# A change to a kernel

A Trainium2 kernel in raw Bass. Each change is traced through the code before it is run; then its result is given, and at the end why.

## The inputs

From the reference program:

~~~python
D_MODEL = 1024
BATCH = 1
SEQ = 512
DEPTH = 1
CHUNK = 64
Q_BLOCK = 128
A_HEADS = 8
A_HEAD_DIM = 64
A_WIDTH = A_HEADS * A_HEAD_DIM
B_HEADS = 8
B_Q_RANK = 256
B_KV_RANK = 128
B_NOPE = 64
B_ROPE = 32
B_V_DIM = 64
B_WIDTH = B_HEADS * B_V_DIM
ROPE_BASE = 10000.0
FFN_HIDDEN = 2816
NORM_EPS = 1e-6
NEG_INF = -1e30
IN_SIZES = (A_WIDTH, A_WIDTH, A_WIDTH, A_HEADS, B_Q_RANK, B_KV_RANK, B_ROPE, D_MODEL, D_MODEL)
IN_WIDTH = 3 * A_WIDTH + A_HEADS + B_Q_RANK + B_KV_RANK + B_ROPE + 2 * D_MODEL
NSA_HEADS = 16
NSA_KV_GROUPS = 2
NSA_HEADS_PER_GROUP = NSA_HEADS // NSA_KV_GROUPS
NSA_HEAD_DIM = 64
CMP_BLOCK = 32
CMP_STRIDE = 16
CMP_HIDDEN = 256
SLC_BLOCK = 64
SLC_TOPN = 16
WINDOW = 512
ROPE_THETA = 500000.0
ROPE_DIM = NSA_HEAD_DIM // 4
FORCED_SCORE = 1.0e4
RET_HEADS = 8
RET_KEY_DIM = 64
RET_VAL_DIM = 128
RET_CHUNK = 128
RET_ROPE_THETA = 10000.0
D_FF = 2816
EPS = 1e-6
GN_EPS = 1e-5
NEG_INF_2 = -1e30
NSA_Q_W = NSA_HEADS * NSA_HEAD_DIM
D_IN = sum(IN_WIDTHS)
def setup_inputs(seed=0):
    out = dict(first_inputs(seed))
    for name, value in second_inputs(seed + 1).items():
        if name != "x":
            out[name + "_2"] = value
    return out
def setup_inputs(seed=0):
    import zlib
    import numpy as np
    out = dict(_drawn_inputs(seed))
    spreads = {}
    factors = {'q_a_norm_g': 8.0,
     'kv_a_norm_g': 6.924,
     'b_gate': 8.0,
     'ffn1_norm_2': 5.867,
     'mix_norm_2': 4.389,
     'cmp_pos_emb_2': 52.201,
     'ret_gn_gain_2': 23.613,
     'ffn2_norm_2': 20.52,
     'final_norm_2': 22.416}
    for name, (base, spread) in spreads.items():
        noise = np.random.default_rng([zlib.crc32(name.encode()), seed]).standard_normal(out[name].shape)
        drawn = base * np.exp(spread * noise) if base else spread * noise
        out[name] = __import__('jax').numpy.asarray(drawn.astype(out[name].dtype))
    for name, factor in factors.items():
        out[name] = (out[name] * factor).astype(out[name].dtype)
    return out
~~~

## The kernel

This version passes the check below. Parts that the changes do not touch are left out, as marked.

~~~python
from contextlib import ExitStack
import numpy as np
import concourse.bass as bass
from concourse import mybir
P = 128
D = 1024
S = 512
KT = D // P
TB = S // P
FF = 2816
FT = FF // P
RING = 4
# ... lines 13 to 43 left out
COLS = {}
# ... lines 45 to 52 left out
def build_program(nc, stream, xt, cols, tables, rows, decays, pos, w2, out):
    top = ExitStack()
    with top:
# ... lines 56 to 70 left out
        ident = sb("ident", [P, P], F32, 88 * K)
        ones = sb("ones", [P, P], F32, 88 * K + 512)
        col = sb("col", [P, P], F32, 89 * K)
# ... lines 74 to 76 left out
        norm_r = sb("norm_r", [P, S], F32, 96 * K)
# ... lines 78 to 99 left out
        banks = [top.enter_context(nc.psum_tensor(f"bank{b}", [P, S], F32)) for b in range(8)]
# ... lines 101 to 113 left out
        def high_part(act, ring, slot, at=slice(0, CW)):
# ... lines 115 to 117 left out
        def low_part(dve, ring, slot, at=slice(0, CW)):
# ... lines 119 to 133 left out
        def mm3(to, a_hi, a_lo, b_hi, b_lo, start=True, stop=True):
            nc.tensor.matmul(to, a_hi, b_hi, start=start, stop=False, skip_group_check=True)
            nc.tensor.matmul(to, a_hi, b_lo, start=False, stop=False, skip_group_check=True)
            return nc.tensor.matmul(to, a_lo, b_hi, start=False, stop=stop, skip_group_check=True)
        def mm2(to, both, first, second, start=True, stop=True):
            nc.tensor.matmul(to, both, first, start=start, stop=False, skip_group_check=True)
            return nc.tensor.matmul(to, both, second, start=False, stop=stop, skip_group_check=True)
        def tile_chunk(slot, to, b_hi, b_lo, at=0, tiles=KT, normed=None):
# ... lines 142 to 148 left out
        norm_sems = {k: sem(f"norm_{k}") for k in ("squared", "summed", "root", "recip", "scaled", "hi", "lo", "low", "added")}
# ... lines 150 to 155 left out
        def scaled_parts(gain):
# ... lines 157 to 165 left out
            def dve_part(dve):
                for k in range(KT):
                    if k >= 4:
                        dve.wait_ge(m["lo"], b["lo"] + k - 3)
                    nc.vector.scalar_tensor_tensor(squares[:, k % 4, :], x[:, k, :], col[:, gain + k:gain + k + 1],
                                                   norm_r[:], ALU.mult, ALU.mult).then_inc(m["scaled"], 1)
# ... lines 172 to 176 left out
                    nc.gpsimd.tensor_tensor(xn_lo[:, k, :], squares[:, k % 4, :], xn_hi[:, k, :],
                                            ALU.subtract).then_inc(m["lo"], 1)
            return act_part, dve_part, pool_part, (m["hi"], b["hi"]), (m["lo"], b["lo"])
        gains_made = sem("gains_made")
        def joint_gains(dve):
            fin, ffn = (col[:, COLS[n]:COLS[n] + KT] for n in ("fin1", "ffn1"))
            weights = col[:, COLS["weights"]:COLS["weights"] + KT]
            nc.vector.tensor_tensor(col[:, COLS["gains"]:COLS["gains"] + KT], fin, ffn, ALU.mult).then_inc(gains_made, 1)
            nc.vector.tensor_tensor(weights, fin, fin, ALU.mult).then_inc(gains_made, 1)
            dve.wait_ge(gains_made, 2)
            nc.vector.tensor_scalar(weights, weights, EPS, None, ALU.add).then_inc(gains_made, 1)
        def joint_root(act):
            act.wait_ge(gains_made, 3)
            weights = col[:, COLS["weights"]:COLS["weights"] + KT]
            nc.scalar.activation(weights, weights, ACT.Sqrt).then_inc(gains_made, 1)
        ffn_sems = {k: sem(f"ffn_{k}") for k in ("scaled", "silu", "product", "hi", "lo", "x", "done")}
        fin_sems = {k: sem(f"fin_{k}") for k in ("square", "added", "summed", "root", "scaled")}
        fin_out = sem("fin_out")
        fin_r = sb("fin_r", [P, S], F32, A0 + 96 * K)
        joint_sq = sb("joint_sq", [P, S], F32, A0 + 42 * K)
        xg_hi = sb("xg_hi", [P, KT, S], F32R, A0 + 16 * K)
# ... lines 198 to 203 stand in the diff
        C1, C3, C2, C4 = range(4)
        S2, S1, S3, S4 = range(4)
        S_AT = ((0, 0), (1, 1), (1, 0), (0, 1))
        S_ORDER = (S1, S2, S4, S3)
        SUM_OF = {S1: 1, S3: 2, S2: 3, S4: 4}
        XZY = ((0, 1, 2), (4, 5, 6))
        assert BODIES == KT
        s_first = sb("s_first", [P, 2, 2, HT * P], F32, A0 + 20 * K)
        s_holes = [sb(f"s_holes{g}", [P, HT, S], F32, (56 + 16 * g) * K) for g in range(2)]
        sp_parts = []
        def next_chunk(sp, n, pairs=0):
            sp.wait_ge(split_lo, 2 * pairs + (n - 1))
            sp.dma_start(w_raw[:, n % 2, :], stream[2 * pairs + n]).then_inc(loaded[n % 2], 16)
        def feed_forward(name, factor, gain, source_done, banks_free, joint=None, closing=None, opened=None):
            first_in, first_down = FIRST[f"{name}_in"], FIRST[f"{name}_down"]
            s, m, f = ffn_sems, norm_sems, fin_sems
            nb = count_up(squared=KT, summed=1, root=1, recip=1, hi=KT, low=KT, added=KT - 1, lo=2)
            first_one, b = ffns[0] == 0, FT * ffns[0]
            x_before, done_before = KT * ffns[0], (KT - 1) * ffns[0]
            ffns[0] += 1
            N_IN, N_DOWN = 4, 4
# ... lines 225 to 270 left out
            lb = count_up(squared=KT, added=KT - 3, summed=1, root=1, recip=1) if closing or opened else None
            ob = count_up(hi=KT, low=KT) if opened else None
            last_bank = banks[2] if opened else banks[0]
            def pe_part(pe):
                slots = []
                for j in range(2):
# ... lines 277 to 280 left out
                    for k in range(KT):
                        pe.wait_ge(m["hi"], nb["hi"] + max(k + 1, banks_free))
                        w = slice(k * P, (k + 1) * P)
                        nc.tensor.matmul(banks[j][:], w_hi[:, slots[j], w], xn_hi[:, k, :], start=k == 0, stop=False,
                                         skip_group_check=True)
                        nc.tensor.matmul(banks[j][:], w_lo[:, slots[j], w], xn_hi[:, k, :], start=False, stop=False,
                                         skip_group_check=True)
                for j in range(2):
                    for k in range(KT):
                        pe.wait_ge(m["low"], nb["low"] + k + 1)
                        last = nc.tensor.matmul(banks[j][:], w_hi[:, slots[j], k * P:(k + 1) * P], xn_lo[:, k, :],
                                                start=False, stop=k == KT - 1, skip_group_check=True)
# ... lines 293 to 297 left out
                for k in range(KT):
                    if k == KT - 2:
                        pe.wait_ge(m["added"], nb["added"] + KT - 1)
                        nc.tensor.matmul(banks[7][:], ones[:], total_sq, start=True, stop=True,
                                         skip_group_check=True).then_inc(m["summed"], 1)
# ... lines 303 to 347 left out
                def down(j, k, start, stop, i=0, n=0):
                    pe.wait_ge(s["lo"], k + (b + 3))
                    slot = ready(pe, first_down, j, i, n)
                    for o in (range(KT) if stop else DOWN_ORDER):
                        if start and o in (0, 4):
                            pe.wait_ge(s["product"], b + FT + 1 + o // 4)
                        if joint and start and o == 7:
                            pe.wait_ge(f["root"], 1)
# ... lines 356 to 361 left out
                if joint:
                    pe.wait_ge(f["added"], KT)
                    nc.tensor.matmul(banks[7][:], ones[:], fin_r[:], start=True, stop=True).then_inc(f["summed"], 1)
# ... lines 365 to 369 left out
                if not lb:
# ... lines 371 to 376 left out
                    slots[j] = ready(pe, first_down, j)
                for o in range(KT):
                    w = slice(o * P, (o + 1) * P)
                    for j in (FT - 2, FT - 1):
                        end = mm3(banks[o][:], w_hi[:, slots[j], w], w_lo[:, slots[j], w], down_hi[:, j % 4, :],
                                  down_lo[:, j % 4, :], False, j == FT - 1)
                        if o == KT - 1:
                            end.then_inc(used, 1)
                    if o < KT - 1:
                        end.then_inc(s["done"], 1)
                if closing:
                    last_scale(pe)
            last_root, last_recip = small[:, 4:4 + TB], small[:, 8:8 + TB]
            def last_scale(pe):
                pe.wait_ge(s["x"], x_before + 1)
                pe.wait_ge(m["added"], lb["added"] + KT - 2)
                pe.wait_ge(m["squared"], lb["squared"] + KT)
                for tb in range(TB):
                    at = slice(tb * P, (tb + 1) * P)
                    nc.tensor.matmul(banks[0][:, tb:tb + 1], total_sq[:, at], ones[:, 0:1], start=True, stop=False,
                                     skip_group_check=True)
# ... lines 398 to 409 stand in the diff
                nc.tensor.matmul(last_bank[:], ones[:], total_sq, start=True, stop=False, skip_group_check=True)
                for k in (KT - 2, KT - 1):
                    pe.wait_ge(m["squared"], lb["squared"] + k + 1)
                    end = nc.tensor.matmul(last_bank[:], ones[:], squares[:, k % 4, :], start=False, stop=k == KT - 1,
                                           skip_group_check=True)
                end.then_inc(m["summed"], 1)
            def act_part(act):
                if joint:
                    act.wait_ge(gains_made, 4)
                for k in range(KT):
                    act.wait_ge(source_done[0], source_done[1] + k)
                    nc.scalar.activation(xn_hi[:, k, :], x[:, k, :], ACT.Identity,
                                         scale=col[:, gain + k:gain + k + 1]).then_inc(m["hi"], 1)
                ahead(high_part, act, first_in, 0)
                for k in range(KT):
                    if k == 2:
                        ahead(high_part, act, first_in, 1)
                    if k >= 4:
                        act.wait_ge(m["added"], nb["added"] + max(k - 4, 1))
                    weight = COLS["weights"] + k
                    nc.scalar.activation(squares[:, k % 4, :], x[:, k, :], ACT.Square,
                                         scale=col[:, weight:weight + 1] if joint else 1.0).then_inc(m["squared"], 1)
                ahead(high_part, act, first_in, 2)
                ahead(high_part, act, first_in, 3)
                for k in range(KT):
                    nc.scalar.activation(scaled_x[:, k, :], x[:, k, :], ACT.Identity,
                                         scale=col[:, gain + k:gain + k + 1]).then_inc(c["gate"], 1)
                act.wait_ge(m["summed"], nb["summed"] + 1)
                nc.scalar.activation(norm_r[:], banks[7][:], ACT.Sqrt,
                                     bias=col[:, COLS["eps2" if joint else "eps"]:COLS["eps2" if joint else "eps"] + 1],
                                     scale=1.0 / D).then_inc(m["root"], 1)
# ... lines 441 to 457 left out
                def snap(n, bank):
                    nc.scalar.activation(snaps[:, n], banks[bank][:, 0:H], ACT.Copy).then_inc(c["gate"], 1)
# ... lines 460 to 490 left out
                for t in range(PLAIN):
# ... lines 492 to 502 left out
                    if joint and t == PLAIN - 1:
                        nc.scalar.activation(fin_r[:], x[:, 0, :], ACT.Square).then_inc(f["added"], 1)
# ... lines 505 to 511 left out
                if joint:
                    act.wait_ge(f["summed"], 1)
                    nc.scalar.activation(fin_r[:], banks[7][:], ACT.Sqrt, bias=col[:, COLS["eps"]:COLS["eps"] + 1],
                                         scale=1.0 / D).then_inc(f["root"], 1)
                with act.Fori(0, FT // 4) as i:
                    for j in range(4):
                        ahead(high_part, act, first_down, j, i, N_DOWN)
                        down_high(j + 2, i * 4 + (j + 2))
                last_of_stream(act, high_part)
                if lb:
                    eps = col[:, COLS["eps"]:COLS["eps"] + 1]
                    nc.scalar.activation(small[:, 0:1], eps, ACT.Sqrt)
                    for k in range(KT):
                        act.wait_ge(s["x"], x_before + k + 1)
                        if k >= 4:
                            act.wait_ge(m["added"], lb["added"] + max(k - 4, 1))
                        nc.scalar.activation(squares[:, k % 4, :], x[:, k, :], ACT.Square).then_inc(m["squared"], 1)
                        if opened:
                            nc.scalar.activation(xg_hi[:, k, :], x[:, k, :], ACT.Identity,
                                                 scale=col[:, opened + k:opened + k + 1]).then_inc(m["hi"], 1)
                    if opened:
                        ahead(high_part, act, FIRST["b2_cmp"], 0)
# ... lines 534 to 539 stand in the diff
                        ahead(part, eng, first_down, j, i, N_DOWN)
            def last_of_stream(eng, part):
                for j in range(FT // 4 * 4, FT):
                    ahead(part, eng, first_down, j)
            def dve_part(dve):
                if first_one:
                    dve.sem_inc(s["product"], 2)
                for k in range(KT):
                    dve.wait_ge(m["hi"], nb["hi"] + k + 1)
                    nc.vector.scalar_tensor_tensor(xn_lo[:, k, :], x[:, k, :], col[:, gain + k:gain + k + 1],
                                                   xn_hi[:, k, :], ALU.mult, ALU.subtract).then_inc(m["low"], 1)
                for j in range(4):
                    ahead(low_part, dve, first_in, j)
                dve.wait_ge(m["root"], nb["root"] + 1)
                nc.vector.reciprocal(norm_r[:], norm_r[:]).then_inc(m["recip"], 1)
                dve.wait_ge(m["recip"], nb["recip"] + 1)
                def normed(to, bank, count):
                    nc.vector.tensor_tensor(to, banks[bank][:], norm_r[:], ALU.mult).then_inc(s["scaled"], 1)
                def gated(to, t, scaled, silus):
                    dve.wait_ge(s["scaled"], scaled)
                    dve.wait_ge(s["silu"], silus)
# ... lines 561 to 568 left out
                def joined(to, bank, n):
                    nc.vector.tensor_tensor(to, banks[bank][:, 0:H], snaps[:, n], ALU.add).then_inc(c["gated"], 1)
                def seven(i, q, more):
# ... lines 572 to 589 left out
                    nc.vector.tensor_tensor(silu[q][:], silu[q][:], norm_r[:], ALU.mult).then_inc(s["scaled"], 1)
                    nc.vector.tensor_tensor(h_tile(i, q, 1), h_tile(i, q, 1), norm_r[:, H:S], ALU.mult)
# ... lines 592 to 594 left out
                    nc.vector.tensor_tensor(h_tile(i, q, 0), banks[x_bank][:, 0:H], norm_r[:, 0:H], ALU.mult
                                            ).then_inc(s["scaled"], 1)
                    gated(h_tile(i, q), q, 4 * i + (2 * (b + PLAIN + q) + 2), 2 * i + (b + PLAIN + q + 1))
                    if joint and q == 1 and more:
                        dve.wait_ge(f["square"], i + 1)
                        dve.wait_ge(f["added"], i + 1)
                        nc.vector.tensor_tensor(fin_r[:], banks[3][:], fin_r[:], ALU.add).then_inc(f["added"], 1)
# ... lines 602 to 631 left out
                if joint:
                    dve.wait_ge(f["root"], 1)
                    nc.vector.reciprocal(fin_r[:], fin_r[:]).then_inc(f["root"], 1)
                    dve.wait_ge(f["root"], 2)
                    for k in range(KT):
                        at = joint + k
                        nc.vector.scalar_tensor_tensor(x[:, k, :], x[:, k, :], col[:, at:at + 1], fin_r[:], ALU.mult,
# ... lines 639 to 641 left out
                for k in range(KT):
                    if k < KT - 1:
                        dve.wait_ge(s["done"], done_before + k + 1)
                    else:
                        finished(dve, first_down, FT - 1)
                    nc.vector.scalar_tensor_tensor(x[:, k, :], banks[k][:], factor, x[:, k, :],
                                                   ALU.mult, ALU.add).then_inc(s["x"], 1)
                    if lb and 2 <= k < KT - 1:
                        squares_to(dve, k - 1)
                if opened:
                    for k in range(KT):
                        dve.wait_ge(m["hi"], ob["hi"] + k + 1)
                        nc.vector.scalar_tensor_tensor(xg_lo[:, k, :], x[:, k, :], col[:, opened + k:opened + k + 1],
                                                       xg_hi[:, k, :], ALU.mult, ALU.subtract).then_inc(m["low"], 1)
                    ahead(low_part, dve, FIRST["b2_cmp"], 0)
                if opened:
                    dve.wait_ge(m["root"], lb["root"] + 1)
                    nc.vector.reciprocal(norm_r[:], norm_r[:]).then_inc(m["recip"], 1)
                    dve.wait_ge(m["recip"], lb["recip"] + 1)
                if closing:
                    squares_to(dve, KT - 2)
# ... lines 663 to 673 stand in the diff
                dve.wait_ge(m["squared"], lb["squared"] + k + 1)
                if k > 1:
                    dve.wait_ge(m["added"], lb["added"] + k - 1)
                nc.vector.tensor_tensor(total_sq, squares[:, 0, :] if k == 1 else total_sq, squares[:, k % 4, :],
                                        ALU.add).then_inc(m["added"], 1)
            def pool_part(pool):
                if first_one:
                    pool.sem_inc(s["lo"], 2)
                pool.wait_ge(m["low"], nb["low"] + KT)
                for k in range(1, KT):
                    pool.wait_ge(m["squared"], nb["squared"] + k + 1)
                    if k > 1:
                        pool.wait_ge(m["added"], nb["added"] + k - 1)
                    nc.gpsimd.tensor_tensor(total_sq, squares[:, 0, :] if k == 1 else total_sq, squares[:, k % 4, :],
                                            ALU.add).then_inc(m["added"], 1)
                def sums(i, q):
                    pool.wait_ge(raw_in[q], 32 * i + (raw_loaded + 32))
                    a11, a12, a21, a22 = (raw_of(n, i, q) for n in (S2, S4, S3, S1))
                    nc.gpsimd.tensor_tensor(a22, a21, a22, ALU.add).then_inc(c["sum"], 1)
                    nc.gpsimd.tensor_tensor(a21, a11, a21, ALU.subtract).then_inc(c["sum"], 1)
                    pool.wait_ge(c["sum"], summed(i, q, 2))
# ... lines 695 to 701 left out
                pool.wait_ge(m["added"], nb["added"] + KT - 1)
                nc.gpsimd.tensor_tensor(t1, b12, b11, ALU.subtract).then_inc(c["sum"], 1)
                nc.gpsimd.tensor_tensor(t3, b22, b12, ALU.subtract).then_inc(c["sum"], 1)
                pool.wait_ge(c["sum"], c0["sum"] + 2)
                nc.gpsimd.tensor_tensor(t2, b22, t1, ALU.subtract).then_inc(c["sum"], 1)
                pool.wait_ge(c["sum"], c0["sum"] + 3)
                nc.gpsimd.tensor_tensor(t4, b21, t2, ALU.subtract).then_inc(c["sum"], 1)
                pool.wait_ge(c["sum"], c0["sum"] + 4)
                for i in range(2):
                    for q in range(2):
                        sums(i, q)
                with pool.Fori(2, BODIES) as i:
                    for q in range(2):
                        sums(i, q)
                def down_low(j, k):
                    pool.wait_ge(s["hi"], k + (b + 1))
                    nc.gpsimd.tensor_tensor(down_lo[:, j % 4, :], h[:, bass.ds(k * S, S)], down_hi[:, j % 4, :],
                                            ALU.subtract).then_inc(s["lo"], 1)
                for j in range(2):
                    down_low(j, j)
                finished(pool, first_in, 2 * FT - 1)
# ... lines 723 to 728 stand in the diff
                if odd:
                    next_chunk(sp, first_chunk)
                with sp.Fori((first_chunk + odd) // 2, at // 2) as i:
                    for n in range(2):
                        next_chunk(sp, n, i)
                if at % 2:
                    next_chunk(sp, at - 1)
                sp.wait_ge(m["added"], nb["added"] + KT - 1)
                raw_to(sp, 0, 0)
                for n in range(2):
                    next_chunk(sp, at + n)
                sp.wait_ge(c["sum"], c0["sum"] + 4)
                raw_to(sp, 0, 1)
                for n in range(2, 4):
                    next_chunk(sp, at + n)
                sp.wait_ge(c["lo"], part_made("lo", 0, 0, 4))
                raw_to(sp, 1, 0)
                with sp.Fori(1, BODIES - 1) as i:
                    for n in range(2):
                        next_chunk(sp, at + n, 2 * i)
                    sp.wait_ge(c["lo"], part_made("lo", i - 1, 1, 4))
# ... lines 750 to 763 left out
            recip_done = (m["recip"], lb["recip"] + 1) if lb else None
# ... lines 765 to 833 left out
        def attention(q_raw, k_raw, v_raw, y_tile, scale, latent, fg):
# ... lines 835 to 841 left out
            def score(pe, h):
# ... lines 843 to 846 left out
                for place_of, qb in enumerate(SCORE_ORDER):
# ... lines 848 to 851 left out
                    else:
                        mm2(score_bank(qb), q_both[:, at], k_own[h % 2][:, 0:n], k_mixed[:, 0:n], True, False)
                        last = nc.tensor.matmul(score_bank(qb)[:, qb * P:n], ident_r[:], tri_r[:], start=False,
                                                stop=True, skip_group_check=True)
                    last.then_inc(s["scored"], 1)
            def units_pe(pe, turns_free=None):
                def turn(h, kb):
                    at_least(pe, s["lo"], 4 * h + kb - 1, z["lo"])
                    for qb in range(kb, TB):
                        if kb == 0:
                            pe.wait_ge(s["scaled"], 4 * h + qb + 1 + z["scaled"])
                        last = nc.tensor.transpose(banks[4 + kb % 2][:, (qb - kb) * P:(qb - kb + 1) * P],
                                                   prob[:, h % 2, OFF[qb] + kb * P:OFF[qb] + (kb + 1) * P], ident[:])
# ... lines 865 to 936 left out
            def exps(act, h, blocks):
                act.wait_ge(s["negated"], h + 1 + z["negated"])
                for qb in blocks:
                    at = prob[:, h % 2, scores_rows(qb)]
                    n = 4 * (h % 2) + qb
                    nc.scalar.activation(at, at, ACT.Exp, bias=neg_top[:, n:n + 1], scale=scale,
# ... lines 943 to 977 left out
            def biased(dve, h):
# ... lines 979 to 990 left out
                nc.vector.tensor_scalar(neg_top[:, n:n + 4], top_s[:, n:n + 4], -scale, None,
# ... lines 992 to 1000 left out
                    nc.vector.tensor_scalar(at, at, inverse[:, n:n + 1], None, ALU.mult).then_inc(s["scaled"], 1)
            def units_dve(dve, between):
                for h in range(HEADS1):
# ... lines 1004 to 1021 left out
                    nc.vector.tensor_tensor(gate_out[:, h % 2, :], banks[3][:], norm_r[:], ALU.mult).then_inc(s["cleared"], 1)
# ... lines 1023 to 1036 left out
        def mixer1():
# ... lines 1038 to 1040 left out
            nb = count_up(squared=KT, summed=1, root=1, recip=1, hi=KT, low=KT, added=KT - 1)
            total_sq = hid[:]
            b = count_up(squared=3, summed=2, root=2, recip=2, scaled=3, hi=3, lo=3)
# ... lines 1044 to 1056 left out
            def pe_part(pe):
                pair_by_parts(pe, fq, (banks[0], banks[1]), xn_hi, xn_lo, (m["hi"], nb["hi"]), (m["low"], nb["low"]))
                for j in range(2, 8):
# ... lines 1060 to 1062 left out
                    for k in range(KT):
                        if j == 3 and k == KT // 2:
                            pe.wait_ge(m["added"], nb["added"] + KT - 1)
                            nc.tensor.matmul(banks[7][:], ones[:], total_sq, start=True, stop=True,
                                             skip_group_check=True).then_inc(m["summed"], 1)
# ... lines 1068 to 1077 left out
                pe.wait_ge(m["recip"], nb["recip"] + 1)
                for tb in range(TB):
                    last = nc.tensor.transpose(banks[7][:, tb:tb + 1], norm_r[0:1, tb * P:(tb + 1) * P], ident[0:1, 0:1])
# ... lines 1081 to 1084 left out
                def cumulated():
                    for tb in range(TB):
                        for n, part in enumerate((lft_hi, lft_lo)):
                            last = nc.tensor.matmul(banks[3][0:8, tb * P:S], part[:, 8 * tb:8 * tb + 8], cumul[:, 0:S - tb * P],
                                                    start=tb == 0 and n == 0, stop=tb == TB - 1 and n == 1,
                                                    skip_group_check=True)
                    last.then_inc(a["lft_t"], 1)
                pe.wait_ge(a["token"], 2)
                for j in range(4):
                    slot = ready(pe, fv, j)
                    for t in range(2):
                        if j == 2 and t == 1:
# ... lines 1097 to 1099 left out
                            for k in range(3):
                                last = nc.tensor.matmul(banks[1 + k // 2][:], ones[:], c_sq[:, k, :], start=k != 1, stop=k != 0)
                                if k:
                                    last.then_inc(m["summed"], 1)
                        if j == 3 and t == 0:
                            pe.wait_ge(m["root"], b["root"] + 2)
# ... lines 1106 to 1109 left out
                        for tb in range(TB):
                            at = slice(tb * P, (tb + 1) * P)
                            last = mm3(banks[4 + tb][:], xn_hi[:, k, at], xn_lo[:, k, at], w_hi[:, slot, w],
                                       w_lo[:, slot, w], k == 0, k == KT - 1)
                    last.then_inc(used, 1)
                    if j == 1:
                        pe.wait_ge(a["c"], 3)
                        pe.wait_ge(a["f_dve"], 4)
                        for tb in range(TB):
                            last = nc.tensor.transpose(banks[3][:, 8 * tb:8 * tb + 8],
                                                       forget[0:8, 0, tb * P:(tb + 1) * P], ident[0:8, 0:8])
# ... lines 1121 to 1124 left out
                for j in range(4):
# ... lines 1126 to 1149 left out
                    if j == 2:
                        for tb in range(TB):
                            pe.wait_ge(a["mk"], tb + 1)
                            at = slice(tb * P, (tb + 1) * P)
                            last = mm3(banks[4 + tb][:], c_hi[:, 2, at], c_lo[:, 2, at], w_hi[:, slot, 0:S],
                                       w_lo[:, slot, 0:S])
                            last.then_inc(a["ready"] if tb < 3 else used, 1)
# ... lines 1157 to 1163 left out
            def act_part(act):
                for k in range(KT):
# ... lines 1166 to 1169 left out
                    nc.scalar.activation(xn_hi[:, k, :], x[:, k, :], ACT.Identity,
                                         scale=col[:, COLS["mix1"] + k:COLS["mix1"] + k + 1]).then_inc(m["hi"], 1)
# ... lines 1172 to 1180 left out
                nc.scalar.activation(norm_r[:], banks[7][:], ACT.Sqrt, bias=col[:, COLS["eps"]:COLS["eps"] + 1],
                                     scale=1.0 / D).then_inc(m["root"], 1)
# ... lines 1183 to 1193 left out
                nc.scalar.activation(forget[0:8, 3, :], forget[0:8, 2, :], ACT.Ln,
                                     bias=col[0:8, COLS["one"]:COLS["one"] + 1]).then_inc(a["f_act"], 1)
# ... lines 1196 to 1210 left out
                for n, width in enumerate((256, 128)):
                    act.wait_ge(m["summed"], b["summed"] + n + 1)
                    nc.scalar.activation(c_r[:, n, :], banks[1 + n][:], ACT.Sqrt, bias=col[:, COLS["eps"]:COLS["eps"] + 1],
                                         scale=1.0 / width).then_inc(m["root"], 1)
# ... lines 1215 to 1257 left out
            def dve_part(dve):
# ... lines 1259 to 1264 left out
                for k in range(KT):
# ... lines 1266 to 1269 left out
                    nc.vector.scalar_tensor_tensor(xn_lo[:, k, :], x[:, k, :], col[:, gain:gain + 1], xn_hi[:, k, :],
# ... lines 1271 to 1274 left out
                dve.wait_ge(m["root"], nb["root"] + 1)
                nc.vector.reciprocal(norm_r[:], norm_r[:]).then_inc(m["recip"], 1)
                dve.wait_ge(m["recip"], nb["recip"] + 1)
                dve.wait_ge(consts_in, 80)
                for j in range(8):
# ... lines 1280 to 1282 left out
                    nc.vector.tensor_tensor(qk_raw[:, j, :], banks[j % 7][:], norm_r[:], ALU.mult).then_inc(a["qk"], 1)
                    if j == 2:
                        dve.wait_ge(a["pos"], 16)
                        step(nc.vector.tensor_copy(rope_s[r, :], rope_i[r, :]))
                        step(nc.vector.tensor_scalar(rope_s[r, :], rope_s[r, :], col[r, COLS["freq"]:COLS["freq"] + 1], None,
# ... lines 1288 to 1296 left out
                for j in range(3):
                    ahead(low_part, dve, fc, j)
                    finished(dve, fc, j)
                    nc.vector.tensor_tensor(y1[:, 4 + j, :], banks[1 + j][:], norm_r[:], ALU.mult).then_inc(a["c"], 1)
# ... lines 1301 to 1309 left out
                nc.vector.tensor_tensor(forget[0:8, 0, :], banks[0][0:8, :], norm_r[0:8, :], ALU.mult
                                        ).then_inc(a["f_dve"], 1)
                nc.vector.tensor_tensor(y1[64:P, 7, :], banks[0][64:P, :], norm_r[64:P, :], ALU.mult).then_inc(a["fk"], 1)
                dve.wait_ge(a["f_dve"], 1)
                nc.vector.tensor_scalar(forget[0:8, 0, :], forget[0:8, 0, :], col[0:8, COLS["bf"]:COLS["bf"] + 1], None,
# ... lines 1315 to 1324 left out
                step(nc.vector.tensor_scalar(rope_s[r, :], rope_s[r, :], col[r, COLS["sgn"]:COLS["sgn"] + 1], None,
# ... lines 1326 to 1339 left out
                for tb in range(TB):
                    nc.vector.tensor_scalar(v_raw[:, tb, :], banks[4 + tb][:], r_token[:, tb:tb + 1], None, ALU.mult
                                            ).then_inc(a["v"], 1)
                a_scaled(dve, 0)
                def between_a(dve, h):
                    if h == 0:
                        dve.wait_ge(a["cum"], 16)
                    if h in (1, 2):
                        dve.wait_ge(m["root"], b["root"] + h)
                        nc.vector.reciprocal(c_r[:, h - 1, :], c_r[:, h - 1, :]).then_inc(m["recip"], 1)
                    if h == 3:
                        dve.wait_ge(m["recip"], b["recip"] + 2)
                        for k in range(3):
                            nc.vector.scalar_tensor_tensor(y1[:, 4 + k, :], y1[:, 4 + k, :], col[:, C_GAINS[k]:C_GAINS[k] + 1],
# ... lines 1354 to 1364 left out
                for tb in range(TB):
                    made(dve, 2, tb, 4, 10)
                    nc.vector.tensor_copy(mv[:, tb, :], banks[4 + tb][:]).then_inc(a["mv"], 1)
# ... lines 1368 to 1375 left out
            def pool_part(pool):
# ... lines 1377 to 1390 left out
                nc.gpsimd.tensor_copy(ident_r[:], ident[:]).then_inc(s["mask"], 1)
# ... lines 1392 to 1470 left out
        def merge_one():
# ... lines 1472 to 1505 left out
            def act_part(act):
# ... lines 1507 to 1512 left out
                for T in range(KT):
                    ahead(high_part, act, fm, T)
                    act.wait_ge(gates_in[(0, 1, 0, 0, 1, 1, 0, 0)[T]], (16, 16, 32, 32, 32, 32, 48, 48)[T])
                    for g in range(2):
                        at = COLS["bgate"] + g * KT + T
                        nc.scalar.activation(m1_temp(T, g), m1_temp(T, g), ACT.Sigmoid, bias=col[:, at:at + 1]
# ... lines 1519 to 1629 left out
        def mixer2(n_mix2, x_done, last_sum, recip_done, opened):
# ... lines 1631 to 1649 left out
            def cmp_pe(pe):
                slots = []
                for j in range(2):
                    slots.append(ready(pe, fc, j))
                    for k in range(KT):
# ... lines 1655 to 1657 left out
                        nc.tensor.matmul(banks[j][:], w_hi[:, slots[j], w], xg_hi[:, k, :], start=k == 0, stop=False,
                                         skip_group_check=True)
                        nc.tensor.matmul(banks[j][:], w_lo[:, slots[j], w], xg_hi[:, k, :], start=False, stop=False,
                                         skip_group_check=True)
                    if j == 0:
                        last_sum(pe)
                for j in range(2):
                    for k in range(KT):
                        if j == 0:
                            pe.wait_ge(norm_sems["low"], opened["low"] + k + 1)
                        last = nc.tensor.matmul(banks[j][:], w_hi[:, slots[j], k * P:(k + 1) * P], xg_lo[:, k, :],
                                                start=False, stop=k == KT - 1, skip_group_check=True)
# ... lines 1670 to 1678 left out
            def cmp_dve(dve):
                dve.wait_ge(*recip_done)
                for kv in range(2):
                    finished(dve, fc, kv)
                    nc.vector.tensor_tensor(ck[:, 2 * kv, :], banks[kv][:], norm_r[:], ALU.mult).then_inc(ck_copied, 1)
# ... lines 1684 to 1693 left out
            def block_sums(kv):
                for g in range(2):
                    for half in range(2):
                        r = slice(64 * half, 64 * half + 64)
                        view = ck[r, 2 * kv + (g != half), :].rearrange("p (n k two) -> p two k n", k=8, two=2)[:, half]
                        for a in range(2):
                            at = COLS["pos"] + 8 * a
                            emb = col[r, at:at + 8].rearrange("p (k o) -> p k o", o=1).to_broadcast([64, 8, 31])
                            yield blk[r, kv, 8 * a:8 * a + 8, 32 * g:32 * g + 31], view[:, :, a:a + 31], emb
            def pe_part(pe):
                for j in range(2):
                    slot = ready(pe, fv, j)
                    for n in range(4):
                        k, w = 4 * j + n, slice(n * 256, (n + 1) * 256)
                        pe.wait_ge(n_lo[0], n_lo[1] + k + 1)
                        for tb in range(TB):
                            at = slice(tb * P, (tb + 1) * P)
                            last = mm3(banks[4 + tb][:, 0:256], xn_hi[:, k, at], xn_lo[:, k, at], w_hi[:, slot, w],
# ... lines 1712 to 1715 left out
                def folded(kv):
                    pe.wait_ge(t["hid"], kv + 1)
                    for half in range(2):
                        last = nc.tensor.matmul(banks[6 + kv][:, 64 * half:64 * half + 64],
                                                pre[:, kv, half * P:(half + 1) * P], fold, start=True, stop=True,
                                                skip_group_check=True)
                    last.then_inc(t["pre"], 1)
                def compressed_k():
                    pe.wait_ge(t["gelu"], 2)
                    for half in range(2):
                        last = nc.tensor.matmul(banks[6][:, 128:192], w2_sb[:, half, :], hidden_k[:, half, :],
                                                start=half == 0, stop=half == 1, skip_group_check=True)
                    last.then_inc(t["kv"], 1)
                def compressed_v():
                    pe.wait_ge(t["gelu"], 4)
                    pe.wait_ge(t["kc"], 4)
                    for g in range(2):
                        for half in range(2):
                            last = nc.tensor.matmul(banks[6][:, 192 + g * P:192 + (g + 1) * P], hidden_v[:, half, g, :],
                                                    w2_sb[:, 2 + half, :], start=half == 0, stop=half == 1,
                                                    skip_group_check=True)
# ... lines 1737 to 1745 left out
                for c in range(8):
                    kv, part = c // 4, c % 4
                    kq_chunk(c)
                    if c == 0:
                        pe.wait_ge(t["gate"], 1)
                        pe.wait_ge(t["v"], 4)
                        for tb in range(TB):
                            last = nc.tensor.transpose(banks[6][:, 48 * tb:48 * tb + 48], gate_fm[0:48, tb * P:(tb + 1) * P],
                                                       ident[0:48, 0:48])
# ... lines 1755 to 1763 left out
                    for n in range(4):
                        k, w = 4 * part + n, slice(n * 256, (n + 1) * 256)
                        both = blk_parts[:, kv, k].rearrange("p t n -> p (t n)")
                        nc.tensor.matmul(banks[4 + kv][:, 0:256], both, w_hi[:, slot, w], start=k == 0, stop=False,
                                         skip_group_check=True)
                        last = nc.tensor.matmul(banks[4 + kv][:, 0:256], both, w_lo[:, slot, w], start=False,
                                                stop=k == 15, skip_group_check=True)
# ... lines 1771 to 1824 left out
            def dve_part(dve):
# ... lines 1826 to 1833 left out
                for tb in range(TB):
                    nc.vector.tensor_copy(nv[:, tb, :], banks[4 + tb][:, 0:256]).then_inc(t["v"], 1)
                ahead(low_part, dve, fg, 0)
                dve.wait_ge(t["tables"], 128)
                nc.vector.tensor_tensor(fold, ident[:, 0:64], ident[:, 64:P], ALU.add)
                for n in range(10):
# ... lines 1840 to 1852 left out
                    bank = bank_of(n)
                    nc.vector.stream_shuffle(swapped[:, n % 2, :], bank[:], SWAP8).then_inc(q["swapped"], 1)
                    if n >= 2:
                        nc.vector.tensor_tensor(nqk[:, n - 2, :], bank[:], nsa_c[:], ALU.mult).then_inc(q["out"], 1)
                    else:
                        for g in range(2):
                            r = slice(64 * g, 64 * g + 64)
                            last = nc.vector.tensor_tensor(nqk[r, 2 * n + 8 + g, :], bank[r, :], nsa_c[r, :], ALU.mult)
# ... lines 1861 to 1923 left out
        def sparse_attention(start):
# ... lines 1925 to 1968 left out
            def pe_part(pe):
                pe.wait_ge(s["zero"], 1)
                def turn(U, kb):
                    at_least(pe, s["lo"], 4 * U + kb - 1, z["lo"])
                    for qb in range(kb, TB):
                        if kb == 0:
                            pe.wait_ge(s["scaled"], 4 * U + qb + 1 + z["scaled"])
                        last = nc.tensor.transpose(banks[4 + kb % 2][:, (qb - kb) * P:(qb - kb + 1) * P],
                                                   nprob[:, U % 2, OFF[qb] + kb * P:OFF[qb] + (kb + 1) * P], ident[:])
# ... lines 1978 to 1984 left out
                def compressed_turn(i, j):
# ... lines 1986 to 1988 left out
                    for qb in range(TB):
                        last = nc.tensor.transpose(banks[7][:, qb * P:(qb + 1) * P],
                                                   cpad[:, j, qb * P:(qb + 1) * P], ident[:])
# ... lines 1992 to 1998 left out
                def retained_values(i):
                    pe.wait_ge(s["cleared"], 4 * i + 1)
                    pe.wait_ge(s["c_lo"], 2 * i + 1)
                    for tb in range(TB):
                        at = slice(tb * P, (tb + 1) * P)
                        last = nc.tensor.matmul(banks[7][:, at], rv_t[:, at], centre[:], start=True, stop=True,
                                                skip_group_check=True)
# ... lines 2006 to 2093 left out
            def centring(dve):
                nc.vector.tensor_scalar(centre[:], ident[:], 1.0 / P, None, ALU.subtract).then_inc(s["zero"], 1)
            def compressed_exps(act, i, j):
                act.wait_ge(s["c_dve"], 11 * (2 * i + j) + 5)
                nc.scalar.activation(csc[:, j], csc[:, j], ACT.Exp, scale=0.125).then_inc(s["c_exp"], 1)
            def exps(act, U, blocks):
                act.wait_ge(s["negated"], U + 1 + z["negated"])
                for qb in blocks:
                    at = nprob[:, U % 2, scores_rows(qb)]
                    n = 4 * (U % 2) + qb
                    nc.scalar.activation(at, at, ACT.Exp, bias=neg_top[:, n:n + 1], scale=0.125,
# ... lines 2105 to 2244 left out
                    nc.vector.tensor_scalar(at, at, inverse[:, n:n + 1], None, ALU.mult).then_inc(s["scaled"], 1)
# ... lines 2246 to 2342 left out
        def retention(nsa):
            s = {k: sem(f"ret_{k}") for k in ("staged_hi", "staged_lo", "scored", "weighted", "hi", "lo", "summed",
                                              "out", "square", "var", "root", "recip", "done", "gated", "cleared")}
# ... lines 2346 to 2388 left out
            def pe_part(pe):
# ... lines 2390 to 2403 left out
                def squares_summed(h):
                    pe.wait_ge(s["square"], h + 1)
                    at_least(pe, s["root"], h)
                    nc.tensor.matmul(banks[5][:], ones[:], gn_sq[:], start=True, stop=True).then_inc(s["var"], 1)
# ... lines 2408 to 2426 left out
            def act_part(act):
# ... lines 2428 to 2433 left out
                def rooted(h):
                    act.wait_ge(s["var"], h + 1)
                    at_least(act, s["done"], h)
                    nc.scalar.activation(gn_r[:], banks[5][:], ACT.Sqrt, bias=col[:, COLS["gneps"]:COLS["gneps"] + 1],
                                         scale=1.0 / P).then_inc(s["root"], 1)
# ... lines 2439 to 2490 left out
            def dve_part(dve, joined):
# ... lines 2492 to 2501 left out
                def normalise(h):
                    dve.wait_ge(s["root"], h + 1)
                    nc.vector.reciprocal(gn_r[:], gn_r[:]).then_inc(s["recip"], 1)
                    dve.wait_ge(s["recip"], h + 1)
                    dve.wait_ge(s["out"], h + 1)
                    at = COLS["ret"] + h
                    nc.vector.scalar_tensor_tensor(r_raw[:, h, :], r_raw[:, h, :], col[:, at:at + 1], gn_r[:], ALU.mult,
# ... lines 2509 to 2547 left out
        def pair_by_parts(pe, first, to, b_hi, b_lo, high, low):
            slots = []
            for j in range(2):
                slots.append(ready(pe, first, j))
                for k in range(KT):
# ... lines 2553 to 2555 left out
                    nc.tensor.matmul(to[j][:], w_hi[:, slots[j], w], b_hi[:, k, :], start=k == 0, stop=False,
                                     skip_group_check=True)
                    nc.tensor.matmul(to[j][:], w_lo[:, slots[j], w], b_hi[:, k, :], start=False, stop=False,
                                     skip_group_check=True)
            for j in range(2):
                for k in range(KT):
                    if j == 0:
                        pe.wait_ge(low[0], low[1] + k + 1)
                    last = nc.tensor.matmul(to[j][:], w_hi[:, slots[j], k * P:(k + 1) * P], b_lo[:, k, :], start=False,
                                            stop=k == KT - 1, skip_group_check=True)
                last.then_inc(used, 1)
        def merge_two(ret, r_low):
# ... lines 2568 to 2581 left out
            def pe_part(pe):
# ... lines 2583 to 2587 left out
                pe.wait_ge(ret["root"], KT)
# ... lines 2589 to 2664 left out
        block = top.enter_context(nc.Block())
        @block.sync
        def _(sp):
            sp.dma_start(col[:], cols[:, P:2 * P]).then_inc(col_in, 16)
            for piece in range(4):
                if piece % 2 == 0:
                    sp.dma_start(w_raw[:, piece // 2, :], stream[piece // 2]).then_inc(loaded[piece // 2], 16)
                tiles = slice(2 * piece, 2 * piece + 2)
                sp.dma_start(x[:, tiles], xt.rearrange("p (k s) -> p k s", s=S)[:, tiles]).then_inc(x_in[piece], 16)
            sp.dma_start(ident[:], cols[:, 0:P]).then_inc(consts_in, 16)
            sp.dma_start(bias_tri[:], tables[:, S:2 * S]).then_inc(consts_in, 16)
            sp.dma_start(bias_chunk[:], tables[:, 2 * S:3 * S]).then_inc(consts_in, 16)
            sp.dma_start(cumul_raw[:], tables[:, 0:S]).then_inc(consts_in, 16)
            sp.dma_start(w2_sb[:], w2.rearrange("p (t d) -> p t d", d=P)).then_inc(consts_in, 16)
            chunk = 2
            for sp_part in sp_parts:
                chunk = sp_part(sp, chunk)
            if chunk % 2:
                next_chunk(sp, chunk)
            with sp.Fori((chunk + 1) // 2, CHUNKS // 2) as i:
                for n in range(2):
# ... lines 2686 to 2693 stand in the diff
        def _(act):
            act.wait_ge(consts_made, 1)
            nc.scalar.activation(small[:, 0:1], ones[:, 0:1], ACT.Copy)
            act.wait_ge(col_in, 16)
            for part in parts:
                part[0](act)
        @block.tensor
        def _(pe):
            pe.sem_inc(used, RING)
            pe.wait_ge(consts_made, 1)
            for part in parts:
                part[1](pe)
        @block.vector
        def _(dve):
            nc.vector.memset(ones[:], 1.0).then_inc(consts_made, 1)
            dve.wait_ge(col_in, 16)
            for part in parts:
                part[2](dve)
        @block.gpsimd
        def _(pool):
            for part in parts:
# ... lines 2715 to 2730 left out
    at = np.cumsum([0, 512, 512, 512, 8, 256, 128, 32, D, D])
# ... lines 2732 to 2764 left out
    row, at = np.arange(P)[:, None], np.arange(S)[None, :]
# ... lines 2766 to 2773 left out
    at = np.cumsum([0, D, P, P, P, P, P, P, 48, S, S, D, D, D, D])
# ... lines 2775 to 2830 left out
~~~

## The check

Each version is built for the chip and then run in the instruction-level simulator with its race detector on. The run must end, and the outputs must be finite and agree with the reference within bounds. A version can fail by a data race, a semaphore race, a deadlock, NaN or inf, wrong values, a read of memory that it has not written, or a refusal by the build. The simulator fills memory that was never written with NaN and refuses most reads of bytes that still belong to an earlier tile.

## Change 1, to the kernel above

~~~diff
--- before.py
+++ after.py
@@ -198,6 +198,7 @@
         xg_lo = sb("xg_lo", [P, KT, S], F32R, A0 + 44 * K)
         ffns = [0]
         PLAIN = 6
+        SHARED = 2
         SEVENS = FT - PLAIN
         BODIES = SEVENS // 2
         UPPER = slice(HT * P, CW)
@@ -398,12 +399,10 @@
                     end = nc.tensor.matmul(banks[0][:, tb:tb + 1], squares[:, (KT - 1) % 4, at], ones[:, 0:1],
                                            start=False, stop=True, skip_group_check=True)
                 end.then_inc(m["summed"], 1)
-                for tb in range(TB):
-                    at = slice(tb * P, (tb + 1) * P)
-                    pe.wait_ge(m["recip"], lb["recip"] + 2 + tb)
-                    end = nc.tensor.matmul(banks[1][:, at], ones[:], norm_r[:, at], start=True, stop=True,
-                                           skip_group_check=True)
-                end.then_inc(m["summed"], 1)
+                pe.wait_ge(m["recip"], lb["recip"] + 1 + TB)
+                for bank in banks[1:3]:
+                    nc.tensor.matmul(bank[:], ones[:], norm_r[:], start=True, stop=True,
+                                     skip_group_check=True).then_inc(m["summed"], 1)
             def last_sum(pe):
                 pe.wait_ge(s["x"], x_before + (3 if opened else 1))
                 pe.wait_ge(m["added"], lb["added"] + KT - 3)
@@ -534,6 +533,15 @@
                     act.wait_ge(m["summed"], lb["summed"] + 1)
                     root, of = (norm_r[:], last_bank[:]) if opened else (last_root, banks[0][:, 0:TB])
                     nc.scalar.activation(root, of, ACT.Sqrt, bias=eps, scale=1.0 / D).then_inc(m["root"], 1)
+                if closing:
+                    act.wait_ge(m["recip"], lb["recip"] + 1)
+                    for tb in range(TB // 2, TB):
+                        nc.scalar.activation(norm_r[:, tb * P:(tb + 1) * P], ident[:], ACT.Identity,
+                                             scale=last_recip[:, tb:tb + 1]).then_inc(m["recip"], 1)
+                    for k in range(KT - SHARED, KT):
+                        nc.scalar.activation(x[:, k, :], x[:, k, :], ACT.Identity, scale=col[:, closing + k:closing + k + 1])
+                    act.wait_ge(m["summed"], lb["summed"] + 3)
+                    nc.scalar.activation(fin_r[:], banks[2][:], ACT.Copy).then_inc(f["root"], 1)
             def stream_down(eng, part):
                 with eng.Fori(0, FT // 4) as i:
                     for j in range(4):
@@ -663,11 +671,11 @@
                     dve.wait_ge(m["root"], lb["root"] + 1)
                     nc.vector.reciprocal(last_recip, last_root).then_inc(m["recip"], 1)
                     dve.wait_ge(m["recip"], lb["recip"] + 1)
-                    for tb in range(TB):
+                    for tb in range(TB // 2):
                         nc.vector.tensor_scalar(norm_r[:, tb * P:(tb + 1) * P], ident[:], last_recip[:, tb:tb + 1], None,
                                                 ALU.mult).then_inc(m["recip"], 1)
                     dve.wait_ge(m["summed"], lb["summed"] + 2)
-                    for k in range(KT):
+                    for k in range(KT - SHARED):
                         nc.vector.scalar_tensor_tensor(x[:, k, :], x[:, k, :], col[:, closing + k:closing + k + 1],
                                                        banks[1][:], ALU.mult, ALU.mult).then_inc(fin_out, 1)
             def squares_to(dve, k):
@@ -723,6 +731,10 @@
                 with pool.Fori(0, FT // 4) as i:
                     for j in range(4):
                         down_low(j + 2, i * 4 + (j + 2))
+                if closing:
+                    pool.wait_ge(f["root"], 3)
+                    for k in range(KT - SHARED, KT):
+                        nc.gpsimd.tensor_tensor(x[:, k, :], x[:, k, :], fin_r[:], ALU.mult).then_inc(f["scaled"], 1)
             def sp_part(sp, first_chunk):
                 at = first_in + 2 * PLAIN
                 odd = first_chunk % 2
@@ -2686,8 +2698,11 @@
                     next_chunk(sp, n, i)
             if CHUNKS % 2:
                 next_chunk(sp, CHUNKS - 1)
-            for k in range(8):
-                sp.wait_ge(fin_out, k + 1)
+            for k in (0, 1, 2, 3, 6, 4, 5, 7):
+                if k < KT - SHARED:
+                    sp.wait_ge(fin_out, k + 1)
+                else:
+                    sp.wait_ge(fin_sems["scaled"], k + 1 + SHARED)
                 sp.dma_start(out[:, k * S:(k + 1) * S], x[:, k, :]).then_inc(stored, 16)
             sp.wait_ge(stored, 16 * KT)
         @block.scalar
~~~

### Trace

1. The diff, hunk by hunk.
 - H1: adds `SHARED = 2`, a Python constant.
 - H2, `last_scale` on PE: four per-block waits and matmuls into `banks[1]` become one wait at `lb["recip"] + 1 + TB`, then a full matmul into `banks[1]` and one into `banks[2]`. Each adds 1 to `m["summed"]`.
 - H3, ACT: a `closing` tail that writes `norm_r` columns 256 to 511, scales `x[:, 6]` and `x[:, 7]` in place, and copies `banks[2]` to `fin_r`. It touches `m["recip"]`, `m["summed"]`, `f["root"]`.
 - H4, DVE: two `norm_r` blocks instead of four, and six output tiles instead of eight.
 - H5, Pool: multiplies `x[:, 6]` and `x[:, 7]` by `fin_r`, waiting on `f["root"]` and adding to `f["scaled"]`.
 - H6, SP: store order 0,1,2,3,6,4,5,7; tiles 6 and 7 wait on `f["scaled"]`.

2. H1 and H4 ranges. `KT = 8`, so DVE covers k = 0..5 and ACT/Pool cover 6 and 7. `TB = 4`: DVE writes blocks 0, 1 and ACT `range(TB // 2, TB)` writes 2, 3. Every column and tile has exactly one owner.

3. `m["recip"]`, counted from `lb["recip"]`. DVE `reciprocal(last_recip, last_root)` makes 1, two DVE `tensor_scalar` add 2, two ACT activations add 2: total 5. PE waits for 1 + 4 = 5. Can mixed increments meet that wait early? No: all five are needed. The wait for 1 on DVE and on ACT: could an ACT increment meet it? ACT increments only after `act.wait_ge(m["recip"], lb["recip"] + 1)`, so the first increment must be the reciprocal. That line closes it.

4. `norm_r`. Earlier in this feed-forward DVE reads it in its multiplications with the banks. ACT's write comes after the DVE reciprocal, which follows those reads on DVE's strict FIFO and signals. ACT and DVE then write disjoint columns. PE reads all of it after 5, so every column is fresh. `last_recip` is `small[:, 8:12]`, written by DVE before recip 1. As an ACT `scale` it is a [128,1] per-partition operand, the form already used with `col`. `ident` is only read here, and was loaded at the start.

5. PE and PSUM. `banks[2]` held down-projection tile 2. DVE reads it in the `x[:, k, :]` update for k = 2, incrementing `s["x"]`. Does `last_scale` wait for that read? Its printed first wait is only `x_before + 1`, but `pe.wait_ge(m["squared"], lb["squared"] + KT)` needs ACT to have squared tile 7, for which ACT waited on `s["x"]` at `x_before + 8`. All eight bank reads are therefore finished. `opened` alone uses `banks[2]` as `last_bank`; in the closing branch `root` comes from `banks[0]`, so no clash arises there.

6. `m["summed"]`. PE makes 1 for the token sums in `banks[0]`, 2 for `banks[1]`, 3 for `banks[2]`. ACT Sqrt waits for 1, DVE for 2, ACT Copy for 3. Matmuls complete in program order (the Trainium skill's TensorE page), so 2 means bank 1 and 3 means bank 2. While DVE reads bank 1, PE writes bank 2 and ACT then reads bank 2. The Trainium skill's PSUM page puts collisions at one bank and quadrant, so different banks are safe. Each output is 512 fp32 columns, exactly one bank, with `start=True`.

7. Values. Block tb of `norm_r` is `ident` times a per-partition reciprocal: a diagonal. `ones.T @ norm_r` sums the 128 rows, giving each column its token's reciprocal in every partition. ACT Identity with `scale` yields the same diagonal as DVE's multiply. Tiles 6 and 7 become (x·gain)·r, against (x·gain)·r on DVE. The result agrees up to rounding.

8. ACT's in-place scaling of `x[:, 6]` and `x[:, 7]`. Who else still uses those bytes? DVE's residual update wrote them, and ACT waited for `s["x"]` at 7 and 8 in the Square loop. The Square reads are earlier on ACT's own queue, and ACT's wait for summed 1 covers them: PE makes that increment only after waiting for `lb["squared"] + KT`. PE reads `squares`, not `x`; DVE's `closing` loop stops at k = 5. No competing access is printed.

9. The scaling instructions carry no increment. Does Pool see them complete? They are followed by `activation(fin_r[:], banks[2][:], ACT.Copy).then_inc(f["root"], 1)`. The skill calls ACT's queue strict FIFO, and the increment fires on completion of an instruction behind both writes, with a PE wait in between. More concretely, the copy waits for summed 3. Could the copy retire while an earlier activation is still writing? On a strict FIFO engine the preceding write streams finish first. Closed by that copy's increment.

10. `f["root"]`. The `joint` feed-forward adds 1 on ACT after its Sqrt and 1 on DVE after `reciprocal(fin_r...)`; the gains printed for `joint` are those of `fin1` and `ffn1`, a single site. The closing copy makes 3, and Pool waits for 3. Can another increment supply it? None is printed. The joint waits at 1 and 2 belong to earlier work and stay satisfied.

11. `fin_r` at `A0 + 96 * K`. In the joint feed-forward it is accumulated and used throughout the sevens and down loops, so it coexists with the common feed-forward buffers. In closing it is written only after all down sums. Tenants from the mixer before would have been consumed to produce `x`. Size and place are unchanged.

12. `f["scaled"]`. SP waits for 6 + 1 + 2 = 9 and 7 + 1 + 2 = 10. This needs eight earlier increments. The joint DVE loop runs `for k in range(KT)` over `x` times `fin_r`, eight trips; its increment falls on lines left out. The constant 9 = KT + 1 is just what one increment per trip gives, then Pool makes 9 and 10. With those eight long complete before closing, 9 cannot be met before Pool's first product nor 10 before its second.

13. Pool operands: `x` and `fin_r` are SBUF, which GpSimd may access; `banks[2]` is not given to it, since the copy to `fin_r` was made by ACT. The two Pool products are independent of one another, so no cross-core read arises. DVE's concurrent products read `x` tiles 0..5 and bank 1, disjoint bytes.

14. SP order. `fin_out` waits are 1,2,3,4, then `scaled` 9, then 5, 6, then `scaled` 10. DVE makes six `fin_out` increments, matching the largest wait 6. Pool does not depend on SP's stores, so no cycle. Eight DMAs give `stored` 128 = 16·KT.

15. Cycle check: reciprocal (DVE) → diagonals (DVE, ACT) → PE banks 1, 2 → DVE products and ACT copy → Pool → SP. ACT's tile scaling precedes its wait for summed 3, but after its recip increments, so PE is not held by it. Acyclic.

16. No fault found. The riskiest new access is Pool's read of `x[:, 6:8]` scaled by ACT without a semaphore of its own; it is closed by the FIFO copy into `fin_r` and `pool.wait_ge(f["root"], 3)`. The remaining doubt is the unseen increment behind the eight in `f["scaled"]`. The forecast is that the version passes.

Verdict before the run: it passes the check (chance of passing: 87 in 100).

### Result

The version passed the check. It also gave the right result on a Trainium2 chip.

## Why change 1 passed

A near version failed with a data race:

~~~text
PsumBankConflict: PSUM bank conflict (core 0): Activation READ(bank1) and the earlier DVE READ(bank1) both use PSUM bank 1, partitions 0-31, and nothing orders them: the earlier instruction is DVE instruction #2453 and engine Activation is only synchronized with DVE instructions through #2447.
[cut]
~~~

From that version to this one:

~~~diff
--- before.py
+++ after.py
@@ -401,6 +401,7 @@
                 end.then_inc(m["summed"], 1)
                 pe.wait_ge(m["recip"], lb["recip"] + 1 + TB)
-                nc.tensor.matmul(banks[1][:], ones[:], norm_r[:], start=True, stop=True,
-                                 skip_group_check=True).then_inc(m["summed"], 1)
+                for bank in banks[1:3]:
+                    nc.tensor.matmul(bank[:], ones[:], norm_r[:], start=True, stop=True,
+                                     skip_group_check=True).then_inc(m["summed"], 1)
             def last_sum(pe):
                 pe.wait_ge(s["x"], x_before + (3 if opened else 1))
@@ -540,6 +541,6 @@
                     for k in range(KT - SHARED, KT):
                         nc.scalar.activation(x[:, k, :], x[:, k, :], ACT.Identity, scale=col[:, closing + k:closing + k + 1])
-                    act.wait_ge(m["summed"], lb["summed"] + 2)
-                    nc.scalar.activation(fin_r[:], banks[1][:], ACT.Copy).then_inc(f["root"], 1)
+                    act.wait_ge(m["summed"], lb["summed"] + 3)
+                    nc.scalar.activation(fin_r[:], banks[2][:], ACT.Copy).then_inc(f["root"], 1)
             def stream_down(eng, part):
                 with eng.Fori(0, FT // 4) as i:
~~~

The place most easily broken is the broadcast of the reciprocals to two readers. DVE reads `banks[1][:]` in its six closing products, and ACT needs the same values for `fin_r`. After PE's matmul nothing orders those two reads against each other. The PSUM page of the Trainium skill says that any two of the three engines on one bank and quadrant at once collide, reads against reads included.

The near version gave both engines `banks[1]`: ACT waited for `lb["summed"] + 2`, just as DVE does, and copied `banks[1][:]`. The message names exactly that pair, an Activation read of bank 1 against an earlier DVE read of bank 1, with nothing ordering them.

The passing version writes the sums twice, `for bank in banks[1:3]:`, and ACT copies `banks[2][:]` after `act.wait_ge(m["summed"], lb["summed"] + 3)`. DVE stays on bank 1, so the two reads never share a bank. Bank 2's earlier content, down tile 2, is finished with: PE waits for `lb["squared"] + KT`, and ACT's square of tile 7 waits for `x_before + 8`, behind DVE's in-order read of bank 2. ACT's wait for 3 also puts its read after PE's write.

The trace in hindsight. The forecast was right. Step 6 decided it: "while DVE reads bank 1, PE writes bank 2 and ACT then reads bank 2", with the rule of one bank and quadrant; step 5 showed bank 2 free. The near version's message confirms that this was the real risk, although step 16 ranked Pool's read of tiles 6 and 7 above it. Step 12 rested on a left-out increment of `f["scaled"]` in the joint loop; the pass settles that doubt for the simulator, and the chip run gave the right result. Step 9's reliance on ACT's in-order queue to cover the unsignalled scaling raised no race in the checked run.

To carry over. When a result in PSUM gains a second reading engine, check whether the two reads are ordered; if not, they need a wait that orders them, or different banks or quadrants, even though both only read.
